# A change to a kernel

A Trainium2 kernel in Tile. Each change is traced through the code before it is run; then its result is given, and at the end why.

## The inputs

From the reference program:

~~~python
D_MODEL = 1024
BATCH = 1
SEQ = 1024
DEPTH = 1
N_MEM = 256
MIX_WIDTH = D_MODEL
POOL_WIDTH = MIX_WIDTH // 2
POOL_GROUPS = 4
POOL_GROUP_DIM = POOL_WIDTH // POOL_GROUPS
POOL_WINDOWS = (2, 4, 8, 16)
GLA_VALUE_WIDTH = MIX_WIDTH - POOL_WIDTH
GLA_KEY_WIDTH = GLA_VALUE_WIDTH // 2
GLA_HEADS = 4
GLA_DK = GLA_KEY_WIDTH // GLA_HEADS
GLA_DV = GLA_VALUE_WIDTH // GLA_HEADS
GLA_GATE_RANK = 16
GLA_GATE_NORMALIZER = 16.0
GLA_CHUNK = 64
OFF_Q = POOL_WIDTH
OFF_K = OFF_Q + GLA_KEY_WIDTH
OFF_V = OFF_K + GLA_KEY_WIDTH
OFF_G = OFF_V + GLA_VALUE_WIDTH
OFF_R = OFF_G + GLA_GATE_RANK
IN_PROJ_WIDTH = OFF_R + GLA_VALUE_WIDTH
XATTN_HEADS = 4
XATTN_HEAD_DIM = D_MODEL // XATTN_HEADS
D_FF = 2816
CONV_WIDTH = 3
EPS = 1e-6
kernel_name = 'hybrid_pool_gla_memxattn_convffn'
_drawn_inputs = setup_inputs
def setup_inputs(seed: int = 0) -> dict:
    key = jax.random.key(seed)
    ks = jax.random.split(key, 24)
    f32 = jnp.float32
    L = DEPTH
    def nrm(k, shape, scale):
        return jax.random.normal(k, shape, f32) * scale
    def gain(k, shape):
        return 1.0 + 0.05 * jax.random.normal(k, shape, f32)
    return {
        'x': jax.random.normal(ks[0], (BATCH, SEQ, D_MODEL), f32),
        'mem': jax.random.normal(ks[1], (BATCH, N_MEM, D_MODEL), f32),
        'norm_mix_w': gain(ks[2], (L, D_MODEL)),
        'w_in': nrm(ks[3], (L, D_MODEL, IN_PROJ_WIDTH), D_MODEL ** -0.5),
        'pool_w': nrm(ks[4], (L, POOL_GROUPS, POOL_GROUP_DIM, POOL_GROUP_DIM), POOL_GROUP_DIM ** -0.5),
        'pool_scale': 0.5 + 0.05 * jax.random.normal(ks[5], (L, POOL_WIDTH), f32),
        'gk_w2': nrm(ks[6], (L, GLA_GATE_RANK, GLA_KEY_WIDTH), GLA_GATE_RANK ** -0.5),
        'gk_b': nrm(ks[7], (L, GLA_KEY_WIDTH), 0.1),
        'gla_norm_w': gain(ks[8], (L, GLA_DV)),
        'w_out': nrm(ks[9], (L, MIX_WIDTH, D_MODEL), MIX_WIDTH ** -0.5),
        'norm_xattn_w': gain(ks[10], (L, D_MODEL)),
        'norm_mem_w': gain(ks[11], (L, D_MODEL)),
        'xattn_wq': nrm(ks[12], (L, D_MODEL, D_MODEL), D_MODEL ** -0.5),
        'xattn_wkv': nrm(ks[13], (L, D_MODEL, 2 * D_MODEL), D_MODEL ** -0.5),
        'xattn_wo': nrm(ks[14], (L, D_MODEL, D_MODEL), D_MODEL ** -0.5),
        'norm_ffn_w': gain(ks[15], (L, D_MODEL)),
        'ffn_w_up': nrm(ks[16], (L, D_MODEL, 2 * D_FF), D_MODEL ** -0.5),
        'ffn_conv_w': nrm(ks[17], (L, CONV_WIDTH, 2 * D_FF), CONV_WIDTH ** -0.5),
        'ffn_conv_b': nrm(ks[18], (L, 2 * D_FF), 0.01),
        'ffn_w_down': nrm(ks[19], (L, D_FF, D_MODEL), D_FF ** -0.5),
        'norm_final_w': gain(ks[20], (D_MODEL,)),
    }
def setup_inputs(seed=0):
    import zlib
    import numpy as np
    out = dict(_drawn_inputs(seed))
    spreads = {}
    factors = {'gk_b': 3.033,
     'norm_xattn_w': 8.0,
     'norm_mem_w': 7.453,
     'ffn_conv_b': 48.639,
     'norm_ffn_w': 8.0}
    for name, (base, spread) in spreads.items():
        noise = np.random.default_rng([zlib.crc32(name.encode()), seed]).standard_normal(out[name].shape)
        drawn = base * np.exp(spread * noise) if base else spread * noise
        out[name] = __import__('jax').numpy.asarray(drawn.astype(out[name].dtype))
    for name, factor in factors.items():
        out[name] = (out[name] * factor).astype(out[name].dtype)
    return out
~~~

## The kernel

This version passes the check below. Parts that the changes do not touch are left out, as marked.

~~~python
from contextlib import ExitStack
import concourse.bass as bass
import concourse.tile as tile
from concourse import mybir
from concourse.masks import make_identity
from concourse._compat import with_exitstack
F32 = mybir.dt.float32
F32R = mybir.dt.float32r
AF = mybir.ActivationFunctionType
ALU = mybir.AluOpType
AX = mybir.AxisListType
PSUM = bass.MemoryType.PSUM
P = 128
T = 1024
D = 1024
KT = D // P
TB = 512
NB = T // TB
M = 256
DFF = 2816
NF = DFF // P
EPS = 1e-6
WINDOWS = (2, 4, 8, 16)
HALO = 16
HK = KT // 2
OFF_Q, OFF_K, OFF_V, OFF_R = 512, 768, 1024, 1552
class Pair:
    def __init__(self, hi, lo):
        self.hi, self.lo = hi, lo
    def __getitem__(self, idx):
        return Pair(self.hi[idx], self.lo[idx])
@with_exitstack
def hybrid_layer(ctx: ExitStack, tc: tile.TileContext, x, mem, norm_mix_w, w_in, pool_w, pool_scale,
# ... lines 34 to 36 left out
    const = ctx.enter_context(tc.tile_pool(name="const", bufs=1))
    big = ctx.enter_context(tc.tile_pool(name="big", bufs=40))
    wts = ctx.enter_context(tc.tile_pool(name="wts", bufs=4))
    tmp = ctx.enter_context(tc.tile_pool(name="tmp", bufs=6))
    small = ctx.enter_context(tc.tile_pool(name="small", bufs=8))
    first = ExitStack()
    mixc = first.enter_context(tc.tile_pool(name="mixc", bufs=1))
    psA = ctx.enter_context(tc.tile_pool(name="psA", bufs=5, space=PSUM))
    psB = ctx.enter_context(tc.tile_pool(name="psB", bufs=3, space=PSUM))
    pin = tc.keep_in_program_order
    uid = [0]
    turn = [0]
    def nm(s):
        uid[0] += 1
        return f"{s}{uid[0]}"
    def f4(*shape):
        return big.tile([P, *shape], F32, tag="big", name=nm("f"))
    def r4(*shape):
        return big.tile([P, *shape], F32R, tag="big", name=nm("r"))
    def t2(n=528):
        return tmp.tile([P, n], F32, tag="tmp", name=nm("t"))
    def sc(n):
        return small.tile([P, n], F32, tag="small", name=nm("s"))
    def bankA():
        return psA.tile([P, 512], F32, tag="psA", name=nm("pa"))
    def bankB():
        return psB.tile([P, 512], F32, tag="psB", name=nm("pb"))
    def bankU():
        turn[0] += 1
        return (bankA if turn[0] % 8 in (0, 1, 5, 6, 7) else bankB)()
    def mm3(ps, l, r, start, stop):
        nc.tensor.matmul(ps, l.hi, r.hi, start=start, stop=False)
        nc.tensor.matmul(ps, l.hi, r.lo, start=False, stop=False)
        nc.tensor.matmul(ps, l.lo, r.hi, start=False, stop=stop)
    def split(dst, src, scale=None):
        if scale is None:
            nc.scalar.activation(dst.hi, src, AF.Copy)
            nc.vector.tensor_tensor(dst.lo, src, dst.hi.bitcast(F32), ALU.subtract)
        else:
            nc.scalar.activation(dst.hi, src, AF.Copy, scale=scale)
            nc.vector.scalar_tensor_tensor(dst.lo, src, scale, dst.hi.bitcast(F32), ALU.mult, ALU.subtract)
    def cols(src, c0):
        return chunk((src[:, c0:c0 + P].rearrange("(k p) c -> p k c", p=P), KT, P))
    def rows(src, k0, nk, c0, n, roomy=False):
        return chunk((src[k0 * P:(k0 + nk) * P, c0:c0 + n].rearrange("(k p) c -> p k c", p=P), nk, n), roomy)
    def wunit(src, a, b, roomy=False):
        if roomy:
            t = r4(2, a, b)
            w = Pair(t[:, 0], t[:, 1])
        else:
            w = Pair(wts.tile([P, a, b], F32R, tag="whi", name=nm("wh")),
                     wts.tile([P, a, b], F32R, tag="wlo", name=nm("wl")))
        ia = nc.scalar.activation(w.hi, src, AF.Copy)
        ib = nc.vector.tensor_tensor(w.lo, src, w.hi.bitcast(F32), ALU.subtract)
        if starting:
            pin(ia)
            pin(ib)
        return w
    def chunk(spec, lasting=False):
        src, a, b, roomy = *spec, early[0]
        raw = []
        def issue():
            if not raw:
                raw.append(f4(a, b) if roomy else wts.tile([P, a, b], F32, tag="wraw", bufs=2, name=nm("wr")))
                dma(raw[0], src)
        if roomy:
            issues.append(issue)
        def unit(half):
            issue()
            return wunit(raw[0][:, half * (a // 2):(half + 1) * (a // 2), :], a // 2, b, lasting)
        return [lambda: unit(0), lambda: unit(1)]
    early, issues = [False], []
    class Stream:
        AHEAD = 2
        def __init__(self):
            self.make, self.units, self.pos = [], [], 0
        def load(self, upto):
            while len(self.units) < min(upto, len(self.make)):
                self.units.append(self.make[len(self.units)]())
        def take(self, ahead=AHEAD):
            self.load(self.pos + 1 + ahead)
            w, self.units[self.pos] = self.units[self.pos], None
            self.pos += 1
            return w
    ws = Stream()
    starting, pinned = [True], [True]
    class Job:
        def __init__(self, specs, gen):
            self.specs, self.gen, self.done, self.open, self.limit = specs, gen, False, False, None
    plan = []
    def job(specs, gen):
        j = Job(specs, gen)
        for c in specs:
            ws.make.extend(c)
        plan.append(j)
        return j
    def step():
        if not plan or not plan[0].open:
            return None
        j = plan[0]
        if j.limit is not None:
            if j.limit == 0:
                return None
            j.limit -= 1
        if not hasattr(j.gen, "__next__"):
            j.gen = j.gen()
        for cost in j.gen:
            return cost
        j.done = True
        plan.pop(0)
        return 0.0
    def fill(us):
        while us > 0:
            c = step()
            if c is None:
                return
            us -= c
    def finish(j):
        while not j.done:
            plan[0].open, plan[0].limit = True, None
            step()
    def weave(chain):
        for us in chain:
            fill(us)
    def proj_feat(ps, h, n=TB):
        for k in range(KT):
            if k % 4 == 0:
                w = ws.take()
            mm3(ps, w[:, k % 4, :], h.k(k), k == 0, k == KT - 1)
            yield n * 3 / 2400
    def proj_tok(banks, feat, nk, step_k, n):
        for kc in range(0, nk, step_k // 2):
            w = ws.take()
            for i, ps in enumerate(banks):
                for kk in range(step_k // 2):
                    a = feat.k(kc + kk)
                    mm3(ps, a[:, i * P:(i + 1) * P], w[:, kk, :], kc + kk == 0, kc + kk == nk - 1)
                    yield n * 3 / 2400
    class Feat:
        def __init__(self, n, nk=KT):
            self.per = 1024 // n
            self.hi = [r4(self.per, n) for _ in range(nk // self.per)]
            self.lo = [r4(self.per, n) for _ in range(nk // self.per)]
        def k(self, k):
            return Pair(self.hi[k // self.per][:, k % self.per, :], self.lo[k // self.per][:, k % self.per, :])
        def slot(self, k):
            return Pair(self.hi[k // self.per], self.lo[k // self.per])
        def put(self, k0, nk, c0, n, src, scale=None):
            for j in range(0, nk, self.per):
                m = min(self.per, nk)
                t, o = (k0 + j) // self.per, (k0 + j) % self.per
                split(Pair(self.hi[t][:, o:o + m, c0:c0 + n], self.lo[t][:, o:o + m, c0:c0 + n]),
                      src[:, j:j + m, :], scale)
    class Parts:
        def __init__(self, n, *parts):
            self.n, self.parts = n, list(parts)
        def k(self, k):
            return self.parts[k // self.n].k(k % self.n)
        def slot(self, k):
            return self.parts[k // self.n].slot(k % self.n)
        def put(self, k0, nk, *a):
            self.parts[k0 // self.n].put(k0 % self.n, nk, *a)
    ident = const.tile([P, P], F32, name="ident")
    make_identity(nc, ident)
    halfneg = const.tile([P, 4], F32, name="halfneg")
    nc.gpsimd.memset(halfneg, -0.5)
    def dma(dst, src):
        ins = nc.sync.dma_start(out=dst, in_=src)
        if starting or pinned:
            pin(ins)
    def bcast_row(src, q=nc.gpsimd):
        w = f4(D)
        ins = q.dma_start(out=w, in_=src.partition_broadcast(P))
        if starting:
            pin(ins)
        return w
    def load_x(t):
        xt = f4(D)
        dma(xt, x[t * P:(t + 1) * P, :])
        return xt
    def inv_rms(xt, junk):
        ss, rs = sc(1), sc(1)
        nc.scalar.activation(junk, xt, AF.Square, accum_out=ss)
        nc.gpsimd.tensor_scalar(ss, ss, 1.0 / D, EPS, ALU.mult, ALU.add)
        nc.gpsimd.tensor_tensor(rs, ss, halfneg[:, 0:1], ALU.pow)
        return rs
    def normed(xt, wb):
        y = f4(D)
        nc.vector.scalar_tensor_tensor(y, xt, inv_rms(xt, y), wb, ALU.mult, ALU.mult)
        return y
    def put_T(xn, feat, c0):
        pss = []
        for q in range(2):
            ps = bankB()
            for j in range(4):
                nc.tensor.transpose(ps[:, j * P:(j + 1) * P], xn[:, (4 * q + j) * P:(4 * q + j + 1) * P], ident)
            pss.append(ps.rearrange("p (k c) -> p k c", k=4))
            feat.put(4 * q, 4, c0, P, pss[q])
        return pss
    def norm_feat(tiles, wb, feat, lead=6.0):
        ahead = normed(tiles[0](), wb)
        yield lead
        for i in range(len(tiles)):
            xn = ahead
            if i + 1 < len(tiles):
                ahead = normed(tiles[i + 1](), wb)
            put_T(xn, feat, i * P)
            yield 5.0
    hmix = [None, None]
    vv, gl, kf, qf, rr, mixs = ([None, None] for _ in range(6))
    def vg_job(b):
        def gen():
            v = vv[b] = [f4(2, 512), f4(2, 512)]
            g = gl[b] = t2(64).rearrange("p (t c) -> p t c", t=4)
            for half in range(2):
                banks = [bankA() for _ in range(4)]
                yield from proj_tok([ps[:, 0:264] for ps in banks], hmix[b], KT, 4, 264)
                for i, ps in enumerate(banks):
                    vt = v[i // 2][:, i % 2, :]
                    if half == 0:
                        nc.scalar.activation(vt[:, 0:264], ps[:, 0:264], AF.Copy)
                    else:
                        nc.vector.tensor_copy(g[:, i, :], ps[:, 248:264])
                        nc.scalar.activation(vt[:, 264:512], ps[:, 0:248], AF.Copy)
        return job([rows(w_in, kc, 4, OFF_V + half * 264, 264) for half in range(2) for kc in (0, 4)], gen)
    def feat_job(src, c0, nf, h, evac, n=TB):
        def gen():
            for f in range(nf):
                ps = bankA()
                yield from proj_feat(ps[:, 0:n], h(), n)
                evac(f, ps[:, 0:n])
        return job([cols(src, c0 + f * P) for f in range(nf)], gen)
    def kq_job(b, off, dst):
        def evac(f, ps):
            if f == 0:
                dst[b] = f4(2, TB)
            nc.scalar.activation(dst[b][:, f, :], ps, AF.Copy)
        return feat_job(w_in, off, 2, lambda: hmix[b], evac)
    def r_job(b):
        def evac(f, ps):
            if f == 0:
                rr[b] = [f4(2, TB), f4(2, TB)]
            nc.scalar.activation(rr[b][f // 2][:, f % 2, :], ps, AF.Copy)
        return feat_job(w_in, OFF_R, 4, lambda: hmix[b], evac)
    def pool_mm(b, g, pooled):
        ps = bankB()
        nc.tensor.matmul(ps, poolw[:, g, :], pooled[:, 0:TB], start=True, stop=True)
        split(mixs[b].k(g), ps, pscale(g))
    def pool_job(b):
        def gen():
            pend = None
            for g, w in enumerate(WINDOWS):
                ps = bankA()
                yield from proj_feat(ps, hmix[b])
                pt = t2()
                nc.vector.tensor_copy(pt[:, 0:HALO], phalo[:, g, :])
                nc.scalar.activation(pt[:, HALO:], ps, AF.Copy)
                if b + 1 < NB:
                    nc.vector.tensor_copy(phalo[:, g, :], pt[:, TB:])
                s, o = pt, 0
                for j in range(g + 1):
                    d = 1 << j
                    o += d
                    s2 = t2()
                    nc.vector.tensor_tensor(s2[:, o:], s[:, o:], s[:, o - d:TB + HALO - d], ALU.add)
                    s = s2
                pooled = s2 = t2()
                nc.vector.scalar_tensor_tensor(pooled[:, 0:TB], s[:, HALO:], 1.0 / w, pt[:, HALO:], ALU.mult,
                                               ALU.subtract)
                if b == 0:
                    nc.vector.tensor_tensor(pooled[:, 0:w], s[:, HALO:HALO + w], invcnt[:, 0:w], ALU.mult)
                    nc.vector.tensor_tensor(pooled[:, 0:w], pooled[:, 0:w], pt[:, HALO:HALO + w], ALU.subtract)
                if pend:
                    pool_mm(*pend)
                    yield 0.9
                pend = (b, g, pooled)
            pool_mm(*pend)
        return job([cols(w_in, g * P) for g in range(4)], gen)
    xres = [None] * 8
    tiles = [0]
    def tile_job(src, feat, b, c0):
        def gen():
            us = [ws.take(0) for _ in range(8)]
            tiles[0] = 0
            for i in range(4):
                for h in range(2):
                    ps = bankA()
                    for k in range(KT):
                        mm3(ps[:, 0:256], feat().k(k)[:, i * P:(i + 1) * P], us[4 * h + k // 2][:, k % 2, :],
                            k == 0, k == KT - 1)
                        yield 0.32
                    xr = xres[4 * b + i][:, c0 + h * 256:c0 + (h + 1) * 256]
                    nc.vector.tensor_tensor(xr, ps[:, 0:256], xr, ALU.add)
                tiles[0] = i + 1
        return job([rows(src, kc, 4, c0 + h * 256, 256, h == 1) for h in range(2) for kc in (0, 4)], gen)
    def tok_job(src, feat, b, c0, n, reload=False):
        sk = 1024 // n
        def gen():
            banks = [bankA() for _ in range(4)]
            yield from proj_tok([ps[:, 0:n] for ps in banks], feat(), KT, sk, n)
            if reload:
                for i in range(4):
                    xres[4 * b + i] = load_x(4 * b + i)
            for i in range(4):
                xr = xres[4 * b + i][:, c0:c0 + n]
                nc.vector.tensor_tensor(xr, banks[i][:, 0:n], xr, ALU.add)
        return job([rows(src, kc, sk, c0, n) for kc in range(0, KT, sk)], gen)
    att = {}
    def kmem_evac(f, ps):
        if f == 0:
            att["K"] = Feat(M)
        att["K"].put(f, 1, 0, M, ps.unsqueeze(1))
    def vmem_gen():
        V = att["V"] = [Pair(r4(D), r4(D)) for _ in range(2)]
        for half in range(2):
            banks = [bankA() for _ in range(2)]
            yield from proj_tok(banks, att["m"], KT, 2, 512)
            for i in range(2):
                split(V[i][:, half * 512:(half + 1) * 512], banks[i])
    hx, oo = [None, None], [None, None]
    def q_job(b, hd):
        def evac(f, ps):
            if f == 0:
                att["q", b, hd] = Feat(TB, 2)
            att["q", b, hd].put(f, 1, 0, TB, ps.unsqueeze(1), 0.0625)
        return feat_job(wq, hd * 256, 2, lambda: hx[b], evac)
    J = {}
# ... lines 364 to 373 left out
        for c0 in (0, 512):
# ... lines 375 to 382 left out
    def allow(*keys):
        for k in keys:
            J[k].open = True
    def load_m(i):
        mt = f4(D)
        dma(mt, mem[i * P:(i + 1) * P, :])
        return mt
# ... lines 390 to 395 left out
    for half in range(2):
# ... lines 397 to 400 left out
        rs = inv_rms(xt, y)
        for half in range(2):
# ... lines 403 to 417 left out
    tm = mixc.tile([P, 130], F32, name="tm")
# ... lines 419 to 427 left out
    invcnt = mixc.tile([P, 16], F32, name="invcnt")
    for t in range(16):
        pin(nc.gpsimd.memset(invcnt[:, t:t + 1], 1.0 / (t + 1)))
    glT = mixc.tile([17, TB], F32, name="glT")
    pin(nc.gpsimd.memset(glT, 1.0))
    qbd = mixc.tile([P, 2, 2, P], F32, name="qbd")
    pin(nc.gpsimd.memset(qbd, 0.0))
    state = mixc.tile([P, 2, P], F32, name="state")
    phalo = mixc.tile([P, 4, HALO], F32, name="phalo")
# ... lines 437 to 444 left out
    gkw = mixc.tile([17, 256], F32, name="gkw")
    pin(nc.sync.dma_start(out=gkw[0:16, :], in_=gk_w2))
    pin(nc.sync.dma_start(out=gkw[16:17, :], in_=gk_b.rearrange("(o c) -> o c", o=1)))
    poolw = mixc.tile([P, 4, P], F32, name="poolw")
    pin(nc.sync.dma_start(out=poolw, in_=pool_w.rearrange("g c d -> c g d")))
    vec = const.tile([P, 181], F32, name="vec")
    def make_vec():
        ps = bankB()
        nc.tensor.transpose(ps[:, 0:88], rows_a[0:88, :], ident[0:88, 0:88])
        nc.tensor.transpose(ps[:, 88:181], rows_b[0:93, :], ident[0:93, 0:93])
        nc.vector.tensor_copy(vec, ps[:, 0:181])
    def cw(j, f):
        return vec[:, j * 44 + f:j * 44 + f + 1]
    def cb(f):
        return vec[:, 132 + f:133 + f]
    def pscale(g):
        return vec[:, 176 + g:177 + g]
    gnw = vec[:, 180:181]
    def gla(b):
        lg = f4(4, 256)
        ps = bankB()
# ... lines 466 to 478 left out
        for ps, a in zs:
            nc.scalar.activation(a, a, AF.Exp, scale=-1.0)
        for ps, a in zs:
            nc.scalar.activation(a, a, AF.Ln, bias=1.0)
        for j, (ps, a) in enumerate(zs):
# ... lines 484 to 488 left out
        for c in range(4):
# ... lines 490 to 559 left out
            nc.vector.tensor_tensor(on3, po3, rs.unsqueeze(2).broadcast_to([P, 4, P]), ALU.mult)
            def close(on3=on3, c=c, cs=cs):
                finish(J["r", b])
                if c == 0:
                    for t in rr[b]:
                        nc.scalar.activation(t, t, AF.Silu)
                ps = bankB()
                for h in range(4):
                    nc.tensor.transpose(ps[:, h * P:(h + 1) * P], on3[:, h, :], ident)
                ps3 = ps.rearrange("p (h e) -> p h e", h=4)
                m = t2(512).rearrange("p (h e) -> p h e", h=4)
                for j in range(2):
                    nc.vector.scalar_tensor_tensor(m[:, 2 * j:2 * j + 2, :], ps3[:, 2 * j:2 * j + 2, :], gnw,
                                                   rr[b][j][:, :, cs], ALU.mult, ALU.mult)
                mixs[b].put(4, 4, c * P, P, m)
# ... lines 575 to 665 left out
    H3 = [Feat(TB)]
# ... lines 667 to 669 left out
    TT = {}
    def whole(feat, k0, c0):
        r = t2(512).rearrange("p (k c) -> p k c", k=HK)
        for j in (0, 2):
            h = feat.slot(k0 + j)[:, :, c0:c0 + P]
            pin(nc.gpsimd.tensor_tensor(r[:, j:j + 2, :], h.hi.bitcast(F32), h.lo.bitcast(F32), ALU.add))
        return r
    def less(dst, a, b):
        nc.vector.tensor_tensor(dst, a, b, ALU.subtract)
    def sums(i, b12=None, b22=None, b11=None, b21=None):
        c0 = i * P
        b11 = b11 or whole(H3[0], 0, c0)
        less(b11, b12 or whole(H3[1], 0, c0), b11)
        TT[1].put(0, HK, c0, P, b11)
        t = whole(H3[1], HK, c0) if b22 is None else t2(512).rearrange("p (k c) -> p k c", k=HK)
        less(t, t if b22 is None else b22, b11)
        TT[2].put(0, HK, c0, P, t)
        b21 = b21 or whole(H3[0], HK, c0)
        less(b21, b21, t)
        TT[4].put(0, HK, c0, P, b21)
    def sums3(i):
        c0 = i * P
        b12, b22 = whole(H3[1], 0, c0), whole(H3[1], HK, c0)
        less(b22, b22, b12)
        TT[3].put(0, HK, c0, P, b22)
    plan[0].open = True
# ... lines 696 to 702 left out
    finish(J["wo", 1, 512])
    first.close()
    wsum = ctx.enter_context(tc.tile_pool(name="wsum", bufs=2))
    def s2():
        return wsum.tile([P, 512], F32, tag="wsum", name=nm("ws"))
    late = []
    NPLAIN = 2
    FP = 2
    gs = {}
    raws = [1]
    def conv(ps, f, halo, keep):
        if keep:
            h = sc(2)
            nc.vector.tensor_copy(h, ps[:, TB - 2:TB])
        c = t2(512)
        nc.scalar.activation(c, ps, AF.Identity, bias=cb(f), scale=cw(2, f))
        nc.vector.scalar_tensor_tensor(c[:, 1:], ps[:, 0:TB - 1], cw(1, f), c[:, 1:], ALU.mult, ALU.add)
        nc.vector.scalar_tensor_tensor(c[:, 2:], ps[:, 0:TB - 2], cw(0, f), c[:, 2:], ALU.mult, ALU.add)
        if halo is not None:
            nc.vector.scalar_tensor_tensor(c[:, 0:1], halo[:, 1:2], cw(1, f), c[:, 0:1], ALU.mult, ALU.add)
            nc.vector.scalar_tensor_tensor(c[:, 0:2], halo, cw(0, f), c[:, 0:2], ALU.mult, ALU.add)
        return (c, h) if keep else (c, None)
    def swiglu(f, b, cg, cv):
        nc.scalar.activation(cg, cg, AF.Silu)
        nc.vector.tensor_tensor(cg, cg, cv, ALU.mult)
        g = r4(2, TB)
        gs[f, b] = Pair(g[:, 0, :], g[:, 1, :])
        split(gs[f, b], cg)
    def up_plain(f):
        def gen():
            u, halo, c = {}, {}, {}
            order = [(i, b) for i in range(2) for b in range(NB)]
            if f == 0:
                order = [(i, b) for b in range(NB) for i in range(2)]
            for i, b in order:
                if b == 0:
                    u[i] = [ws.take(0), ws.take(0 if f == 0 else ws.AHEAD)]
                ps = bankA() if f == 0 else bankU()
                for k in range(KT):
                    mm3(ps, u[i][k // HK][:, k % HK, :], H3[b].k(k), k == 0, k == KT - 1)
                    yield 0.65
                def close(i=i, b=b, ps=ps):
                    c[i, b], halo[i] = conv(ps, i * NF + f, halo.get(i), b == 0)
                    if (1 - i, b) in c:
                        swiglu(f, b, c[0, b], c[1, b])
                if f == 0:
                    late.append(close)
                else:
                    close()
        return job([cols(w_up, (off + f) * P) for off in (0, NF)], gen)
    def strassen_units(f):
        st = {}
        def raw(i):
            raws[0] += 1
            pool, tag, bufs = (wsum, "wraw3", 1) if raws[0] % 3 == 0 else (wts, "wraw", 2)
            t = pool.tile([P, KT, P], F32, tag=tag, bufs=bufs, name=nm("wr"))
            c0 = (i * NF + f) * P
            dma(t, w_up[:, c0:c0 + P].rearrange("(k p) c -> p k c", p=P))
            return t[:, 0:HK, :], t[:, HK:KT, :]
        def v4():
            return s2().rearrange("p (k c) -> p k c", k=HK)
        def a11():
            st[11], st[12] = raw(0)
            return wunit(st[11], HK, P)
        def n2():
            st[21], st[22] = raw(1)
            st[1], st[2] = v4(), v4()
            nc.gpsimd.tensor_tensor(st[1], st[21], st[22], ALU.add)
            nc.gpsimd.tensor_tensor(st[2], st[1], st[11], ALU.subtract)
            return wunit(st[2], HK, P)
        def n3():
            st[3] = v4()
            nc.gpsimd.tensor_tensor(st[3], st[11], st[21], ALU.subtract)
            return wunit(st[3], HK, P)
        def n4():
            nc.gpsimd.tensor_tensor(st[2], st[12], st[2], ALU.subtract)
            return wunit(st[2], HK, P)
        return [a11, n2, lambda: wunit(st[12], HK, P), lambda: wunit(st[1], HK, P), n3, n4,
                lambda: wunit(st[22], HK, P)]
    def up_strassen(f, between=None):
        fg, fv = f, NF + f
        def gen():
            def product(B):
                w, ps = ws.take(), bankU()
                for k in range(HK):
                    mm3(ps, w[:, k, :], B(k), k == 0, k == HK - 1)
                    yield 0.65
                return ps
            def add(dst, ps, other):
                nc.vector.tensor_tensor(dst, ps, other, ALU.add)
            ps = yield from product(lambda k: H3[0].k(k))
            g0, u = t2(512), t2(512)
            nc.scalar.activation(g0, ps, AF.Copy)
            ps = yield from product(lambda k: TT[2].k(k))
            add(u, ps, g0)
            ps = yield from product(lambda k: H3[0].k(HK + k))
            add(g0, ps, g0)
            cg0, hg = conv(g0, fg, None, True)
            if between:
                yield from between[1]()
            ps = yield from product(lambda k: TT[1].k(k))
            g1 = t2(512)
            add(g1, ps, u)
            ps = yield from product(lambda k: TT[3].k(k))
            v1 = t2(512)
            add(v1, ps, g1)
            add(u, ps, u)
            ps = yield from product(lambda k: H3[1].k(HK + k))
            add(g1, ps, g1)
            cg1, _ = conv(g1, fg, hg, False)
            ps = yield from product(lambda k: TT[4].k(k))
            add(u, ps, u)
            cv0, hv = conv(u, fv, None, True)
            swiglu(f, 0, cg0, cv0)
            cv1, _ = conv(v1, fv, hv, False)
            swiglu(f, 1, cg1, cv1)
        units = strassen_units(f)
        if between:
            return job([units[:3], *between[0], units[3:]], gen)
        return job([units], gen)
    def down_mm(ps, f0, t, us):
        for i, u in enumerate(us):
            g = gs[f0 + i, t // 4]
            mm3(ps, g[:, (t % 4) * P:(t % 4 + 1) * P], u[:, 0, :], i == 0, i == len(us) - 1)
            yield 0.65
    def down_norm():
        wb, y7, sq7 = bcast_row(norm_final_w), f4(D), sc(2)
        u = [ws.take(0) for _ in range(8)]
        for t in range(8):
            for half in range(2):
                hs = slice(half * 512, (half + 1) * 512)
                ps = bankU()
                yield from down_mm(ps, NF - 2 * FP, t, [u[j + 2 * half] for j in (0, 1, 4, 5)])
                xr = xres[t][:, hs]
                nc.vector.tensor_tensor(xr, ps, xr, ALU.add)
                if t == 7:
                    nc.scalar.activation(y7[:, hs], xr, AF.Square, scale=1.0 / 32, accum_out=sq7[:, half:half + 1])
                    nc.vector.tensor_tensor(xr, xr, wb[:, hs], ALU.mult)
            if t < 7:
                nc.sync.dma_start(out=out[t * P:(t + 1) * P, :], in_=normed(xres[t], wb))
        ss, rs = sc(1), sc(1)
        nc.gpsimd.tensor_scalar(ss, sq7[:, 0:1], sq7[:, 1:2], EPS, ALU.add, ALU.add)
        nc.gpsimd.tensor_tensor(rs, ss, halfneg[:, 0:1], ALU.pow)
        nc.vector.tensor_scalar(y7[:, 0:512], xres[7][:, 0:512], rs, None, ALU.mult)
        nc.scalar.activation(y7[:, 512:], xres[7][:, 512:], AF.Copy, scale=rs)
        for q, hs in ((nc.sync, slice(0, 512)), (nc.scalar, slice(512, D))):
            q.dma_start(out=out[7 * P:, hs], in_=y7[:, hs])
    def down(part):
        def gen():
            for half in range(2):
                u = [ws.take(0), ws.take()]
                for t in range(8):
                    ps = bankU()
                    yield from down_mm(ps, part * FP, t, u)
                    xr = xres[t][:, half * 512:(half + 1) * 512]
                    nc.vector.tensor_tensor(xr, ps, xr, ALU.add)
        return [rows(w_down, part * FP, FP, half * 512, 512) for half in range(2)], gen
    plain = [up_plain(f) for f in range(NPLAIN)]
    up_strassen(2, down(0))
    up_strassen(3)
    for part in range(1, NF // FP - 2):
        up_strassen(2 * part + 2)
        job(*down(part))
        up_strassen(2 * part + 3)
    for f in range(NF - 2, NF):
        up_strassen(f)
    job([rows(w_down, k0, FP, half * 512, 512, k0 == NF - FP) for k0 in (NF - 2 * FP, NF - FP) for half in range(2)],
        down_norm)
    ws.load(ws.pos + 4)
    plain[0].open = True
    fill(6.0)
    for i in (1, 2, 4):
        TT[i] = Feat(TB, HK)
    b2 = put_T(xn, H3[1], 3 * P)
    for i in range(3):
        sums(i, None, None, *(b1[i] if i < len(b1) else ()))
    sums(3, *b2)
    finish(plain[0])
    ws.load(ws.pos + 4)
    TT[3] = Feat(TB, HK)
    for i in range(4):
        sums3(i)
    for f in late:
        f()
    finish(plain[1])
    for j in list(plan):
        finish(j)
_INS = ["x", "mem", "norm_mix_w", "w_in", "pool_w", "pool_scale", "gk_w2", "gk_b", "gla_norm_w", "w_out",
        "norm_xattn_w", "norm_mem_w", "xattn_wq", "xattn_wkv", "xattn_wo", "norm_ffn_w", "ffn_w_up",
        "ffn_conv_w", "ffn_conv_b", "ffn_w_down", "norm_final_w"]
def kernel(**inputs):
# ... lines 894 to 898 left out
    for name in _INS:
# ... lines 900 to 903 left out
        args.append(nc.dram_tensor(f"in_{name}_dram", a.shape, mybir.dt.from_np(a.dtype), kind="ExternalInput").ap())
    args.append(nc.dram_tensor("out_0_dram", (T, D), F32, kind="ExternalOutput").ap())
# ... lines 906 to 910 left out
~~~

## The check

Each version is built for the chip and then run in the instruction-level simulator with its race detector on. The run must end, and the outputs must be finite and agree with the reference within bounds. A version can fail by a data race, a semaphore race, a deadlock, NaN or inf, wrong values, a read of memory that it has not written, or a refusal by the build. The simulator fills memory that was never written with NaN and refuses most reads of bytes that still belong to an earlier tile. Tile gives a tile its slot at its first write; tiles of one tag take their slots in the order in which the code first writes them, while other ready work may be reordered; a deadlock over slots is found when the kernel is built.

## Change 1, to the kernel above

~~~diff
--- before.py
+++ after.py
@@ -702,191 +702,282 @@
         xn = normed(xres[4 + i], wb_f)
     finish(J["wo", 1, 512])
     first.close()
-    wsum = ctx.enter_context(tc.tile_pool(name="wsum", bufs=2))
+    upp = ExitStack()
+    wsum = upp.enter_context(tc.tile_pool(name="wsum", bufs=2))
+    dram = ctx.enter_context(tc.tile_pool(name="dram", bufs=1, space=bass.MemoryType.DRAM))
     def s2():
         return wsum.tile([P, 512], F32, tag="wsum", name=nm("ws"))
-    late = []
-    NPLAIN = 2
-    FP = 2
-    gs = {}
+    NPRE = 3
+    KH = NF // 2
     raws = [1]
-    def conv(ps, f, halo, keep):
-        if keep:
-            h = sc(2)
-            nc.vector.tensor_copy(h, ps[:, TB - 2:TB])
-        c = t2(512)
-        nc.scalar.activation(c, ps, AF.Identity, bias=cb(f), scale=cw(2, f))
-        nc.vector.scalar_tensor_tensor(c[:, 1:], ps[:, 0:TB - 1], cw(1, f), c[:, 1:], ALU.mult, ALU.add)
-        nc.vector.scalar_tensor_tensor(c[:, 2:], ps[:, 0:TB - 2], cw(0, f), c[:, 2:], ALU.mult, ALU.add)
-        if halo is not None:
-            nc.vector.scalar_tensor_tensor(c[:, 0:1], halo[:, 1:2], cw(1, f), c[:, 0:1], ALU.mult, ALU.add)
-            nc.vector.scalar_tensor_tensor(c[:, 0:2], halo, cw(0, f), c[:, 0:2], ALU.mult, ALU.add)
-        return (c, h) if keep else (c, None)
-    def swiglu(f, b, cg, cv):
-        nc.scalar.activation(cg, cg, AF.Silu)
-        nc.vector.tensor_tensor(cg, cg, cv, ALU.mult)
-        g = r4(2, TB)
-        gs[f, b] = Pair(g[:, 0, :], g[:, 1, :])
-        split(gs[f, b], cg)
-    def up_plain(f):
-        def gen():
-            u, halo, c = {}, {}, {}
-            order = [(i, b) for i in range(2) for b in range(NB)]
-            if f == 0:
-                order = [(i, b) for b in range(NB) for i in range(2)]
-            for i, b in order:
-                if b == 0:
-                    u[i] = [ws.take(0), ws.take(0 if f == 0 else ws.AHEAD)]
-                ps = bankA() if f == 0 else bankU()
-                for k in range(KT):
-                    mm3(ps, u[i][k // HK][:, k % HK, :], H3[b].k(k), k == 0, k == KT - 1)
-                    yield 0.65
-                def close(i=i, b=b, ps=ps):
-                    c[i, b], halo[i] = conv(ps, i * NF + f, halo.get(i), b == 0)
-                    if (1 - i, b) in c:
-                        swiglu(f, b, c[0, b], c[1, b])
-                if f == 0:
-                    late.append(close)
-                else:
-                    close()
-        return job([cols(w_up, (off + f) * P) for off in (0, NF)], gen)
-    def strassen_units(f):
+    G = [dram.tile([P, 2, TB], F32, name=f"gd{f}", tag=f"gd{f}") for f in range(NF)]
+    XS = [dram.tile([P, D], F32, name=f"xd{t}", tag=f"xd{t}") for t in range(8)]
+    def add(dst, a, b):
+        nc.vector.tensor_tensor(dst, a, b, ALU.add)
+    def padd(dst, a, b):
+        nc.gpsimd.tensor_tensor(dst, a, b, ALU.add)
+    def copy(dst, src):
+        nc.scalar.activation(dst, src, AF.Copy)
+    def mm3c(ps, l, r, start, stop):
+        kw = dict(skip_group_check=True)
+        nc.tensor.matmul(ps, l.hi, r.hi, start=start, stop=False, **kw)
+        nc.tensor.matmul(ps, l.hi, r.lo, start=False, stop=False, **kw)
+        nc.tensor.matmul(ps, l.lo, r.hi, start=False, stop=stop, **kw)
+    def product(ps, B, fresh):
+        w = ws.take()
+        for k in range(HK):
+            mm3c(ps, w[:, k, :], B(k), fresh and k == 0, k == HK - 1)
+            yield 0.7
+    def b11(k):
+        return H3[0].k(k)
+    def b21(k):
+        return H3[0].k(HK + k)
+    def b22(k):
+        return H3[1].k(HK + k)
+    def raw_up(f, i):
+        raws[0] += 1
+        pool, tag, bufs = (wsum, "wraw3", 1) if raws[0] % 3 == 0 else (wts, "wraw", 2)
+        t = pool.tile([P, KT, P], F32, tag=tag, bufs=bufs, name=nm("wr"))
+        c0 = (i * NF + f) * P
+        dma(t, w_up[:, c0:c0 + P].rearrange("(k p) c -> p k c", p=P))
+        return t[:, 0:HK, :], t[:, HK:KT, :]
+    def up_units(f, part):
         st = {}
-        def raw(i):
-            raws[0] += 1
-            pool, tag, bufs = (wsum, "wraw3", 1) if raws[0] % 3 == 0 else (wts, "wraw", 2)
-            t = pool.tile([P, KT, P], F32, tag=tag, bufs=bufs, name=nm("wr"))
-            c0 = (i * NF + f) * P
-            dma(t, w_up[:, c0:c0 + P].rearrange("(k p) c -> p k c", p=P))
-            return t[:, 0:HK, :], t[:, HK:KT, :]
         def v4():
             return s2().rearrange("p (k c) -> p k c", k=HK)
-        def a11():
-            st[11], st[12] = raw(0)
+        def u1():
+            st[11], st[12] = raw_up(f, 0)
             return wunit(st[11], HK, P)
-        def n2():
-            st[21], st[22] = raw(1)
+        def u6():
+            if 11 not in st:
+                st[11], st[12] = raw_up(f, 0)
+            st[21], st[22] = raw_up(f, 1)
             st[1], st[2] = v4(), v4()
-            nc.gpsimd.tensor_tensor(st[1], st[21], st[22], ALU.add)
+            padd(st[1], st[21], st[22])
             nc.gpsimd.tensor_tensor(st[2], st[1], st[11], ALU.subtract)
             return wunit(st[2], HK, P)
-        def n3():
+        def u7():
             st[3] = v4()
             nc.gpsimd.tensor_tensor(st[3], st[11], st[21], ALU.subtract)
             return wunit(st[3], HK, P)
-        def n4():
+        def u3():
             nc.gpsimd.tensor_tensor(st[2], st[12], st[2], ALU.subtract)
             return wunit(st[2], HK, P)
-        return [a11, n2, lambda: wunit(st[12], HK, P), lambda: wunit(st[1], HK, P), n3, n4,
-                lambda: wunit(st[22], HK, P)]
-    def up_strassen(f, between=None):
-        fg, fv = f, NF + f
+        head = [u1, lambda: wunit(st[12], HK, P)]
+        tail = [u6, lambda: wunit(st[1], HK, P), u7, u3, lambda: wunit(st[22], HK, P)]
+        return {"pre": head, "post": tail, "all": head + tail}[part]
+    begun = {}
+    def up_pre(f):
         def gen():
-            def product(B):
-                w, ps = ws.take(), bankU()
-                for k in range(HK):
-                    mm3(ps, w[:, k, :], B(k), k == 0, k == HK - 1)
-                    yield 0.65
-                return ps
-            def add(dst, ps, other):
-                nc.vector.tensor_tensor(dst, ps, other, ALU.add)
-            ps = yield from product(lambda k: H3[0].k(k))
-            g0, u = t2(512), t2(512)
-            nc.scalar.activation(g0, ps, AF.Copy)
-            ps = yield from product(lambda k: TT[2].k(k))
-            add(u, ps, g0)
-            ps = yield from product(lambda k: H3[0].k(HK + k))
-            add(g0, ps, g0)
-            cg0, hg = conv(g0, fg, None, True)
-            if between:
-                yield from between[1]()
-            ps = yield from product(lambda k: TT[1].k(k))
-            g1 = t2(512)
-            add(g1, ps, u)
-            ps = yield from product(lambda k: TT[3].k(k))
-            v1 = t2(512)
-            add(v1, ps, g1)
-            add(u, ps, u)
-            ps = yield from product(lambda k: H3[1].k(HK + k))
-            add(g1, ps, g1)
-            cg1, _ = conv(g1, fg, hg, False)
-            ps = yield from product(lambda k: TT[4].k(k))
-            add(u, ps, u)
-            cv0, hv = conv(u, fv, None, True)
-            swiglu(f, 0, cg0, cv0)
-            cv1, _ = conv(v1, fv, hv, False)
-            swiglu(f, 1, cg1, cv1)
-        units = strassen_units(f)
-        if between:
-            return job([units[:3], *between[0], units[3:]], gen)
-        return job([units], gen)
-    def down_mm(ps, f0, t, us):
-        for i, u in enumerate(us):
-            g = gs[f0 + i, t // 4]
-            mm3(ps, g[:, (t % 4) * P:(t % 4 + 1) * P], u[:, 0, :], i == 0, i == len(us) - 1)
-            yield 0.65
-    def down_norm():
-        wb, y7, sq7 = bcast_row(norm_final_w), f4(D), sc(2)
-        u = [ws.take(0) for _ in range(8)]
-        for t in range(8):
-            for half in range(2):
-                hs = slice(half * 512, (half + 1) * 512)
-                ps = bankU()
-                yield from down_mm(ps, NF - 2 * FP, t, [u[j + 2 * half] for j in (0, 1, 4, 5)])
-                xr = xres[t][:, hs]
-                nc.vector.tensor_tensor(xr, ps, xr, ALU.add)
-                if t == 7:
-                    nc.scalar.activation(y7[:, hs], xr, AF.Square, scale=1.0 / 32, accum_out=sq7[:, half:half + 1])
-                    nc.vector.tensor_tensor(xr, xr, wb[:, hs], ALU.mult)
-            if t < 7:
-                nc.sync.dma_start(out=out[t * P:(t + 1) * P, :], in_=normed(xres[t], wb))
-        ss, rs = sc(1), sc(1)
-        nc.gpsimd.tensor_scalar(ss, sq7[:, 0:1], sq7[:, 1:2], EPS, ALU.add, ALU.add)
-        nc.gpsimd.tensor_tensor(rs, ss, halfneg[:, 0:1], ALU.pow)
-        nc.vector.tensor_scalar(y7[:, 0:512], xres[7][:, 0:512], rs, None, ALU.mult)
-        nc.scalar.activation(y7[:, 512:], xres[7][:, 512:], AF.Copy, scale=rs)
-        for q, hs in ((nc.sync, slice(0, 512)), (nc.scalar, slice(512, D))):
-            q.dma_start(out=out[7 * P:, hs], in_=y7[:, hs])
-    def down(part):
+            ps = bankU()
+            yield from product(ps, b11, True)
+            sa, ug = f4(2, TB), f4(2, TB)
+            copy(sa[:, 0, :], ps)
+            yield from product(ps, b21, False)
+            copy(ug[:, 0, :], ps)
+            begun[f] = sa, ug
+        return job([up_units(f, "pre")], gen)
+    def conv(u, f):
+        c = f4(2, TB)
+        u, v = (t.rearrange("p b t -> p (b t)") for t in (u, c))
+        nc.scalar.activation(v, u, AF.Identity, bias=cb(f), scale=cw(2, f))
+        nc.vector.scalar_tensor_tensor(v[:, 1:], u[:, 0:T - 1], cw(1, f), v[:, 1:], ALU.mult, ALU.add)
+        nc.vector.scalar_tensor_tensor(v[:, 2:], u[:, 0:T - 2], cw(0, f), v[:, 2:], ALU.mult, ALU.add)
+        return c
+    def up(f):
+        pre = f < NPRE
         def gen():
-            for half in range(2):
-                u = [ws.take(0), ws.take()]
-                for t in range(8):
-                    ps = bankU()
-                    yield from down_mm(ps, part * FP, t, u)
-                    xr = xres[t][:, half * 512:(half + 1) * 512]
-                    nc.vector.tensor_tensor(xr, ps, xr, ALU.add)
-        return [rows(w_down, part * FP, FP, half * 512, 512) for half in range(2)], gen
-    plain = [up_plain(f) for f in range(NPLAIN)]
-    up_strassen(2, down(0))
-    up_strassen(3)
-    for part in range(1, NF // FP - 2):
-        up_strassen(2 * part + 2)
-        job(*down(part))
-        up_strassen(2 * part + 3)
-    for f in range(NF - 2, NF):
-        up_strassen(f)
-    job([rows(w_down, k0, FP, half * 512, 512, k0 == NF - FP) for k0 in (NF - 2 * FP, NF - FP) for half in range(2)],
-        down_norm)
+            x = bankU()
+            if pre:
+                sa, ug = begun.pop(f)
+            else:
+                yield from product(x, b11, True)
+                sa, ug = f4(2, TB), f4(2, TB)
+                copy(sa[:, 0, :], x)
+                z = bankU()
+                yield from product(z, b21, True)
+                add(ug[:, 0, :], z, sa[:, 0, :])
+            def out(dst):
+                if pre:
+                    add(dst, x, sa[:, 0, :])
+                else:
+                    copy(dst, x)
+            yield from product(x, lambda k: TT[2].k(k), pre)
+            out(sa[:, 1, :])
+            y = bankU()
+            yield from product(y, lambda k: TT[1].k(k), True)
+            sb, uv = f4(2, TB), f4(2, TB)
+            copy(sb[:, 1, :], y)
+            yield from product(x, lambda k: TT[3].k(k), False)
+            out(sb[:, 0, :])
+            padd(uv[:, 1, :], sb[:, 0, :], sb[:, 1, :])
+            yield from product(y, b22, False)
+            add(ug[:, 1, :], y, sa[:, 1, :])
+            cg = conv(ug, f)
+            yield from product(x, lambda k: TT[4].k(k), False)
+            out(uv[:, 0, :])
+            cv = conv(uv, NF + f)
+            nc.scalar.activation(cg, cg, AF.Silu)
+            nc.vector.tensor_tensor(cg, cg, cv, ALU.mult)
+            dma(G[f], cg)
+        return job([up_units(f, "post" if pre else "all")], gen)
+    def down():
+        R = [None] * 8
+        a1, a2, xs = [None] * KH, [None] * KH, [None] * KH
+        wd = w_down.rearrange("(h k p) c -> k p h c", h=2, p=P)
+        def wpair(k, c0):
+            t = wts.tile([P, 2, 512], F32, tag="wraw", bufs=2, name=nm("wr"))
+            dma(t, wd[k, :, :, c0:c0 + 512])
+            return t[:, 0, :], t[:, 1, :]
+        def wrow(k, h):
+            t = wts.tile([P, 2, 512], F32, tag="wraw", bufs=2, name=nm("wr"))
+            dma(t, wd[k, :, h, :].rearrange("p (a c) -> p a c", a=2))
+            return t[:, 0, :], t[:, 1, :]
+        def unit(src):
+            w = Pair(wts.tile([P, 512], F32R, tag="whi", name=nm("wh")),
+                     wts.tile([P, 512], F32R, tag="wlo", name=nm("wl")))
+            split(w, src)
+            return w
+        def half():
+            return dsum.tile([P, 512], F32, tag="dsum", name=nm("ds"))
+        def psub(dst, a, b):
+            nc.gpsimd.tensor_tensor(dst, a, b, ALU.subtract)
+        def load(k):
+            a1[k], a2[k] = f4(2, TB), f4(2, TB)
+            dma(a1[k], G[k])
+            dma(a2[k], G[KH + k])
+        def banks():
+            return [bankU() for _ in range(4)]
+        def run(ps, a, b, fresh, k):
+            for t in range(4):
+                mm3c(ps[t], a[:, t * P:(t + 1) * P], b, fresh and k == 0, k == KH - 1)
+                yield 0.7
+        def units12(k):
+            load(k)
+            b11, b21 = wpair(k, 0)
+            return unit(a1[k][:, 0, :]), unit(b11), unit(a2[k][:, 0, :]), unit(b21)
+        def units65(k):
+            g1, g2 = a1[k], a2[k]
+            b11, b12 = wrow(k, 0)
+            b22 = wpair22(k)
+            x = xs[k // 2][:, k % 2, :] if k % 2 else None
+            if x is None:
+                xs[k // 2] = f4(2, TB)
+                x = xs[k // 2][:, 0, :]
+            padd(x, g1[:, 1, :], g2[:, 1, :])
+            less(g1[:, 1, :], g1[:, 0, :], g1[:, 1, :])
+            less(g1[:, 0, :], x, g1[:, 0, :])
+            t1, t2_ = half(), half()
+            psub(t1, b12, b11)
+            psub(t2_, b22, t1)
+            return unit(g1[:, 0, :]), unit(t2_), unit(x), unit(t1)
+        def wpair22(k):
+            t = half()
+            dma(t, wd[k, :, 1, 512:1024])
+            return t
+        def units3(k):
+            g1, g2 = a1[k], a2[k]
+            less(g2[:, 0, :], g2[:, 0, :], g1[:, 0, :])
+            return unit(g2[:, 0, :]), unit(wpair22(k))
+        def units7(k):
+            g1 = a1[k]
+            b12, b22 = wpair(k, 512)
+            psub(g1[:, 0, :], b22, b12)
+            return unit(g1[:, 1, :]), unit(g1[:, 0, :])
+        def units4(k):
+            g1, g2 = a1[k], a2[k]
+            b11, b21 = wpair(k, 0)
+            t = half()
+            psub(t, b21, b11)
+            psub(t, t, g1[:, 0, :])
+            return unit(g2[:, 1, :]), unit(t)
+        feed = [lambda k=k, u=u: u(k) for u in (units12, units65, units3, units7, units4) for k in range(KH)]
+        ready = []
+        pos = [0]
+        def take(ahead):
+            while len(ready) < min(len(feed), pos[0] + 1 + ahead):
+                ready.append(feed[len(ready)]())
+            u, ready[pos[0]] = ready[pos[0]], None
+            pos[0] += 1
+            return u
+        def gen():
+            wb = bcast_row(norm_final_w)
+            X, Z = banks(), banks()
+            for k in range(KH):
+                a, b, c, d = take(0 if k == KH - 1 else 1)
+                yield from run(X, a, b, True, k)
+                yield from run(Z, c, d, True, k)
+            for t in range(8):
+                R[t] = f4(D)
+                dma(R[t], XS[t])
+            s1 = []
+            for t in range(4):
+                s1.append(t2(512))
+                copy(s1[t], X[t])
+                add(R[t][:, 0:512], Z[t], R[t][:, 0:512])
+                padd(R[t][:, 0:512], s1[t], R[t][:, 0:512])
+            Y = banks()
+            for k in range(KH):
+                a, b, c, d = take(1)
+                yield from run(X, a, b, False, k)
+                yield from run(Y, c, d, True, k)
+            for t in range(4):
+                s = t2(512)
+                copy(s, X[t])
+                padd(R[t][:, 512:], s, R[t][:, 512:])
+                s = t2(512)
+                copy(s, Y[t])
+                padd(R[4 + t][:, 512:], s, R[4 + t][:, 512:])
+            for k in range(KH):
+                a, b = take(2)
+                yield from run(Y, a, b, False, k)
+            for t in range(4):
+                add(R[t][:, 512:], Y[t], R[t][:, 512:])
+                nc.sync.dma_start(out=out[t * P:(t + 1) * P, :], in_=normed(R[t], wb))
+            for k in range(KH):
+                a, b = take(2)
+                yield from run(X, a, b, False, k)
+            for t in range(4):
+                s = t2(512)
+                copy(s, X[t])
+                padd(R[4 + t][:, 512:], s, R[4 + t][:, 512:])
+            for k in range(KH):
+                a, b = take(2)
+                yield from run(X, a, b, False, k)
+            for t in range(4):
+                r = R[4 + t]
+                add(r[:, 0:512], X[t], r[:, 0:512])
+                nc.sync.dma_start(out=out[(4 + t) * P:(5 + t) * P, :], in_=normed(r, wb))
+        return gen
+    for f in range(NPRE):
+        up_pre(f)
+    for f in range(NF):
+        up(f)
     ws.load(ws.pos + 4)
-    plain[0].open = True
+    plan[0].open = True
     fill(6.0)
     for i in (1, 2, 4):
         TT[i] = Feat(TB, HK)
     b2 = put_T(xn, H3[1], 3 * P)
+    for t in range(8):
+        dma(XS[t], xres[t])
+        xres[t] = None
     for i in range(3):
         sums(i, None, None, *(b1[i] if i < len(b1) else ()))
+        plan[0].open = True
+        fill(3.0)
     sums(3, *b2)
-    finish(plain[0])
-    ws.load(ws.pos + 4)
+    plan[0].open = True
+    fill(6.0)
     TT[3] = Feat(TB, HK)
     for i in range(4):
         sums3(i)
-    for f in late:
-        f()
-    finish(plain[1])
     for j in list(plan):
         finish(j)
+    upp.close()
+    dsum = ctx.enter_context(tc.tile_pool(name="dsum", bufs=4))
+    J["down"] = job([], down())
+    finish(J["down"])
 _INS = ["x", "mem", "norm_mix_w", "w_in", "pool_w", "pool_scale", "gk_w2", "gk_b", "gla_norm_w", "w_out",
         "norm_xattn_w", "norm_mem_w", "xattn_wq", "xattn_wkv", "xattn_wo", "norm_ffn_w", "ffn_w_up",
         "ffn_conv_w", "ffn_conv_b", "ffn_w_down", "norm_final_w"]
~~~

### Trace

1. The diff, in order.
- Pools: `wsum` moves to the stack `upp`; a DRAM pool `dram` is opened, with tiles `G[0..21]` of [P, 2, 512] and `XS[0..7]` of [P, 1024].
- Helpers `add`, `padd`, `copy`, `mm3c` (with `skip_group_check`), and `product`, which accumulates into a bank handed to it.
- `up_units`, `up_pre`, `conv` and `up` replace the plain and Strassen jobs. Tags touched: `big`, `whi`, `wlo`, `wraw`, `wraw3`, `wsum`, `psA`, `psB`.
- `down` becomes one Strassen product over K in 11 steps, in five passes, with bank sets `X`, `Z`, `Y` and tag `dsum`.
- The driver writes `xres` to `XS`, fills between `sums`, closes `upp` and opens `dsum`.

2. Do the weights still meet the right operands? Tail units are `u6` (A21+A22-A11), `st[1]` (A21+A22), `u7` (A11-A21), `u3`, `st[22]`. The products are `TT[2]`, `TT[1]`, `TT[3]`, `b22`, `TT[4]` in that order, the same pairs as in the old list. Call the products P1 (A11), P3 (A12), P2, P4, P5, P6, P7. For f >= 3, `x` holds P1, then P1+P2, then +P5, then +P7. `z` holds P3 and `y` holds P4, then P4+P6. So ug is (P1+P3, P1+P2+P4+P6) and uv is (P1+P2+P5+P7, P1+P2+P5+P4), as before. For f < 3, `x` starts at P2 and `out` adds `sa[:, 0, :]`, which is P1. The values agree.

3. Does reading a bank in mid-accumulation lose the sum? `start` is true only for `fresh and k == 0` on the first of three matmuls. The Trainium skill's PSUM page says that Vector and Scalar accesses leave the written-bits alone, that `last_mm` has no effect, and that a synchronised read in mid-group is allowed. Each accumulator is its own bank tile, so no other `first_mm` clears its bits. Closed.

4. Slots of `big` (40). H3 takes 2 x 8 = 16, since `per` is 2, and the four TT feats take 4 x 4 = 16. Three `begun` pairs add 6, giving 38. In `up(0)`, `sb` and `uv` make 40. `cg` then needs one more while `sa` is still needed by `out(uv[:, 0, :])`. Is any slot free? `sb` is last read by `padd(uv[:, 1, :], sb[:, 0, :], sb[:, 1, :])`, which does not depend on `cg`, so its slot comes back. `cv` comes after `ug` and `sa` have been read for the last time. Tight, but it moves.

5. Do the `xres` tiles leave in time? `dma(XS[t], xres[t])` stands before every `sums`, so the first TT writes come after those reads in code order. At that point H3 16, xres 8 and `begun[0]` 2 make 26. The three fills run `up_pre` 0, 1, 2 one at a time: a job costs 8 x 0.7 = 5.6, and the following job is closed until opened. `up(0)` cannot start before `TT[3]` is made.

6. Raw weights. `raws` starts at 1, so the first loads are 2 (`wraw`), 3 (`wraw3`), 4 (`wraw`), then 5 and 6 for `up(0)`. The test `if 11 not in st` reloads A11 and A12 for the post part, whose `st` is new. `st[12]` exists when `u3` reads it. `wsum` has two slots: `st[1]` is finished before `st[3]` is written. Closed.

7. Down-stage space. `wsum` held 2 x 2 KiB plus one 4 KiB raw; `dsum` holds 4 x 2 KiB, the same 8 KiB. `whi` units of [P, 512] are 2 KiB as before. Big tiles: 22 for `a1`/`a2`, 6 for `xs`, 8 for `R`, 1 for `wb`, which is 37, leaving at least 3 for `normed`. The view `"(h k p) c"` has 2 x 11 x 128 = 2816 rows, which matches.

8. `take(1)` in `units12` builds entries 0 and 1 at the start, eight units against four `whi` slots. Is that a cycle? Entry 1's splits wait for entry 0's matmuls, and those need only entry 0's units and banks X and Z. Other ready work may be reordered, so the matmuls proceed. This alone does not stop the build.

9. PSUM banks in `down`. `bankU` picks `psA` (5 slots) for `turn[0] % 8 in (0, 1, 5, 6, 7)` and `psB` (3 slots) for residues 2, 3, 4. `X, Z = banks(), banks()` is eight consecutive turns, hence exactly 5 of psA and 3 of psB: every bank. The printed calls before them number 3 (pre) + 3 x 2 + 19 x 3 = 66. If no left-out line calls `bankU`, X gets residues 3, 4, 5, 6 (2 B, 2 A) and Z gets 7, 0, 1, 2 (3 A, 1 B).

10. Then `Y = banks()` takes turns 75 to 78, residues 3, 4, 5, 6 again: 2 B and 2 A. Only Z has been released, which gives 3 A and 1 B. X is still live, since `run(X, a, b, False, k)` follows in the second, fourth and fifth passes. Y therefore lacks one psB slot.

11. Could a different start value of `turn` save it? Let X hold b banks of psB. Z holds 3-b of psB and 1+b of psA. Y has X's residues, so it needs b of psB and 4-b of psA. Fitting requires b <= 3-b and 4-b <= 1+b, so b <= 1.5 and b >= 1.5; no whole number does it. The shortage holds for every offset, whatever the hidden lines add.

12. Can reordering free an X bank first? X's banks are released only after the last pass with `units4`. Its operands use `whi`/`wlo` slots after those of `units65`, because tiles of one tag are first written in code order. Each `units65` entry has four units, of which `unit(x)` and `unit(t1)` are read by `run(Y, c, d, True, k)`. That run covers all four Y banks, the blocked one included, so those two units keep their slots. Entry 0 pins two of four and entry 1 pins the rest; later units find no slot. The last X matmuls wait for weight slots, those wait for Y's matmuls, and Y's bank waits for X. The cycle is closed.

13. Remaining places. `padd` and `psub` touch SBUF only, so GpSimd is legal there; each `add` has one PSUM input. `G[f]` is written by `dma(G[f], cg)` before `load` reads it, under a tracked tile. No earlier fault appears in the printed lines.

14. Forecast: arithmetic, up stage and SBUF slots hold. The certain fault on every schedule is the request for `Y` with X held and the wrong mix of psA and psB free. It should show as a deadlock over slots when the kernel is built.

Verdict before the run: it deadlocks (chance of passing: 4 in 100).

### Result

The version deadlocked.

~~~text
DeadlockException: Deadlock detected!
Tile pb1957_10156 (needed by I-10229, InstMatmult from kernel.py::723) is waiting for a slot of tag 'psB' of pool 'psB' (bufs=3); all of that tag's slots are held by pb1815_9609, pb1816_9610, pb1956_10155.
Tile wh1990_10250 (needed by I-10252, InstActivation from kernel.py::73) is waiting for a slot of tag 'whi' of pool 'wts' (bufs=4); all of that tag's slots are held by wh1969_10179, wh1971_10183, wh1981_10206, wh1983_10210.
Tile ds2001_10298 (needed by I-10300, InstTensorTensor from kernel.py::844) is waiting for a slot of tag 'dsum' of pool 'dsum' (bufs=4); all of that tag's slots are held by ds1988_10246, ds1989_10247, ds1999_10292, ds2000_10297.
Tile wr2035_10444 (needed by I-10445, InstDMACopy from kernel.py::204) is waiting for a slot of tag 'wraw' of pool 'wts' (bufs=2); all of that tag's slots are held by wr2010_10341, wr2023_10393.
If the tiles on a line above must be live at the same time, raise bufs= for their tag or give some of them another tag.
  line 997, in kernel: with tile.TileContext(nc) as tc:
~~~

## Trying a fix

Steps 10 to 12 found this. `pb1957_10156` is a `Y` bank; `pb1815_9609` and `pb1816_9610` are `X`'s, `pb1956_10155` is `Y`'s first. The held `whi` tiles are both entries' `unit(x)` and `unit(t1)`. One repair is to give `Z` and `Y` one pool mix that `X` leaves free.

~~~diff
--- before.py
+++ after.py
@@ -848,5 +848,5 @@
             dma(a2[k], G[KH + k])
         def banks():
-            return [bankU() for _ in range(4)]
+            return [bankA(), bankB(), bankB(), bankB()]
         def run(ps, a, b, fresh, k):
             for t in range(4):
@@ -903,5 +903,5 @@
         def gen():
             wb = bcast_row(norm_final_w)
-            X, Z = banks(), banks()
+            X, Z = [bankA() for _ in range(4)], banks()
             for k in range(KH):
                 a, b, c, d = take(0 if k == KH - 1 else 1)
~~~

`X` keeps four of five `psA` slots. `Z` takes the fifth and all three of `psB`; `Y` takes the same four once `Z` has been added into `R`. That read waits on no `Y` matmul. The `whi`, `dsum` and `wraw` waits should then clear in order. `big` still needs at most 37 plus the three for `normed`. The remaining risk is a fault that the build stop hid: no values, races or DRAM round trips have been simulated yet. Chance of passing: 72 in 100.

The patched version passed the check.

The run confirms the bank mix as the only fault the check found: the patched version also passed on values and races, but was not run on a chip. The patch cures the fault for the check and keeps all five passes and the reads in mid-accumulation. It gives up the rotation by `bankU` in `down`: `X` can start only on `psA` slots. The two hunks were run together. No other printed place shows the slip.

## Why change 1 failed

The mix of banks decides it, not their number: a bank freed in one pool cannot serve a tile of the other. The mix comes from the code of `bankU`, and the message shows the tile waiting for a slot of tag `psB` of pool `psB`. Before the change no printed job kept a bank from `bankU` while later requests waited on it; `up_plain(0)`, which did hold banks for `late`, took them from `bankA`. The order of first writes in `whi` keeps X from leaving early.

On a chip. The build stops while the instructions are being ordered, so no program exists and nothing reaches a chip.

The trace in hindsight. The forecast was right, by the real cause. Steps 9 to 11 decided it, and step 12 named the weight cycle.

Step 5 is false in "The three fills run `up_pre` 0, 1, 2 one at a time". There are five fills: the first `fill(6.0)` runs `up_pre` 0, the three `fill(3.0)` run `up_pre` 1 and 5 of the 8 matmul steps of `up_pre` 2, and the last `fill(6.0)` ends it.

Step 9's offset rested on left-out lines not calling `bankU`; step 11 removed that dependence. Step 8's view that `units12` alone does not stop the build holds, since the patched version was built with those lines unchanged. The values in steps 2 and 3, not run in the failing version, passed in the patched version.

To carry over. When a change keeps accumulators in PSUM across passes and draws them from two pools by a rotating counter, count the slots per tag for each set held and released, at the counter's start, or for every start where it is not known. Eight banks in all is not enough if the next set needs another mix than the released one gives back.
